# A change to a kernel

A Trainium2 kernel in Tile. Each change is traced through the code before it is run; then its result is given, and at the end why.

## The inputs

From the reference program:

~~~python
D_MODEL = 1024
BATCH = 1
SEQ = 1024
DEPTH = 2
N_MIXERS = 2
CONV_WIDTH = 3
HEAD_DIM = 64
N_Q_HEADS = D_MODEL // HEAD_DIM
N_KV_HEADS = 4
GROUP = N_Q_HEADS // N_KV_HEADS
WINDOW = 128
BLOCK = 128
D_FF = ((8 * D_MODEL // 3 + 255) // 256) * 256
QKV_WIDTH = (N_Q_HEADS + 2 * N_KV_HEADS) * HEAD_DIM
N_CONV_LAYERS = (DEPTH + 1) // 2
N_ATTN_LAYERS = DEPTH // 2
EPS = 1e-6
kernel_name = "hybrid_shortconv_swa_sink_alibi_swiglu"
_drawn_inputs = setup_inputs
def setup_inputs(seed: int = 0) -> dict:
    key = jax.random.key(seed)
    ks = jax.random.split(key, 14)
    f32 = jnp.float32
    d = D_MODEL
    def w(k, shape, fan_in):
        return jax.random.normal(k, shape, f32) * (fan_in ** -0.5)
    return {
        "x": jax.random.normal(ks[0], (BATCH, SEQ, d), f32),
        "conv_w_in": w(ks[1], (N_CONV_LAYERS, d, 3 * d), d),
        "conv_w": w(ks[2], (N_CONV_LAYERS, CONV_WIDTH, d), CONV_WIDTH),
        "conv_w_out": w(ks[3], (N_CONV_LAYERS, d, d), d),
        "attn_w_qkv": w(ks[4], (N_ATTN_LAYERS, d, QKV_WIDTH), d),
        "attn_q_gain": 1.0 + 0.05 * jax.random.normal(ks[5], (N_ATTN_LAYERS, HEAD_DIM), f32),
        "attn_k_gain": 1.0 + 0.05 * jax.random.normal(ks[6], (N_ATTN_LAYERS, HEAD_DIM), f32),
        "attn_sinks": 0.5 * jax.random.normal(ks[7], (N_ATTN_LAYERS, N_Q_HEADS), f32),
        "attn_w_o": w(ks[8], (N_ATTN_LAYERS, N_Q_HEADS * HEAD_DIM, d), N_Q_HEADS * HEAD_DIM),
        "norm_mixer": 1.0 + 0.05 * jax.random.normal(ks[9], (DEPTH, d), f32),
        "norm_ffn": 1.0 + 0.05 * jax.random.normal(ks[10], (DEPTH, d), f32),
        "ffn_w_gate_up": w(ks[11], (DEPTH, d, 2 * D_FF), d),
        "ffn_w_down": w(ks[12], (DEPTH, D_FF, d), D_FF),
    }
def setup_inputs(seed=0):
    import zlib
    import numpy as np
    out = dict(_drawn_inputs(seed))
    spreads = {}
    factors = {'attn_q_gain': 6.288, 'attn_k_gain': 6.275, 'attn_sinks': 200.0}
    for name, (base, spread) in spreads.items():
        noise = np.random.default_rng([zlib.crc32(name.encode()), seed]).standard_normal(out[name].shape)
        drawn = base * np.exp(spread * noise) if base else spread * noise
        out[name] = __import__('jax').numpy.asarray(drawn.astype(out[name].dtype))
    for name, factor in factors.items():
        out[name] = (out[name] * factor).astype(out[name].dtype)
    return out
~~~

## The kernel

This version passes the check below. Parts that the changes do not touch are left out, as marked.

~~~python
import heapq
from collections import deque
from contextlib import ExitStack
from types import SimpleNamespace
import concourse.bass as bass
import concourse.tile as tile
from concourse import mybir
from concourse._compat import with_exitstack
F32 = mybir.dt.float32
F32R = mybir.dt.float32r
AF = mybir.ActivationFunctionType
ALU = mybir.AluOpType
P = 128
D = 1024
T = 1024
NK = D // P
NB = T // P
HD = 64
NH = 16
DFF = 2816
NF = DFF // P
NCONV = 3
# ... lines 23 to 30 stand in the diff
C_SINK = C_CONV + NCONV * NK
C_QG = C_SINK + NK
C_KG = C_QG + 1
C_INVS = C_KG + 1
C_NEGS = C_INVS + NH
C_ONES = C_NEGS + NK
C_HALF = C_ONES + 1
C_ID = C_HALF + 2
C_DIST = C_ID + P
# ... lines 40 to 51 stand in the diff
KINDS = 7
SUMS = {2: 3, 3: 0, 5: 2, 6: 1}
GROUP = 4
HALF = T // 2
RING = 8
PAIRS = NF // 2
# ... lines 58 to 61 left out
def trunk_kernel(ctx: ExitStack, tc: tile.TileContext, xT, small, w_in, w_out, w_q, w_v, w_o, w_gu, w_dn, out):
# ... lines 63 to 67 left out
    def slot(tag, shape=(P, D), dtype=F32, bufs=1):
        uid[0] += 1
        return sb.tile(list(shape), dtype, tag=tag, name=f"{tag}_{uid[0]}", bufs=bufs)
    def pair_slot(tag):
        return slot(tag, (P, 2, D), F32R)
    def bank(tag):
        uid[0] += 1
        return pm.tile([P, 512], F32, tag=tag, name=f"{tag}_{uid[0]}", bufs=4 if tag == "acc" else 1)
    def plain(ap):
        return ap.bitcast(F32)
    class Weights:
        def __init__(self, tags=None):
            self.tags = tags
            self.raw = slot(tags[0]) if tags else slot("WR", bufs=2)
            self.hi = self.lo = None
        def alloc(self):
            if self.tags:
                self.hi, self.lo = (slot(t, dtype=F32R) for t in self.tags[1:])
                return
            self.hi = slot("WH", dtype=F32R, bufs=2)
            self.lo = slot("WL", dtype=F32R, bufs=2)
        def load(self, src, k0, n):
            c = slice(k0 * P, (k0 + n) * P)
            nc.sync.dma_start(self.raw[:, c].rearrange("p (k c) -> p k c", c=P), src)
        def load_pairs(self, src, k0, n):
            c = slice(k0 * P, (k0 + n) * P)
            p = slice(k0 // 2 * P, (k0 + n + 1) // 2 * P)
# ... lines 95 to 98 left out
        def split(self, k0, n, hi_eng, lo_eng):
            c = slice(k0 * P, (k0 + n) * P)
            if self.hi is None:
# ... lines 102 to 130 left out
    def product(ps, w, operands, n=None):
# ... lines 132 to 145 left out
        slot(tag, bufs=2)
# ... lines 147 to 150 left out
    X = [slot(f"X{k}") for k in range(NK)]
    ident = cst[:, C_ID : C_ID + P]
# ... lines 153 to 156 left out
    def finish_x(stage, m, first, hi_eng=act, ss_eng=pool, parts=1):
# ... lines 158 to 195 left out
        ps = bank("P3")
# ... lines 197 to 200 left out
    def token_r_rows():
        ss = state["ss"]
        one = slot("s0", (P, P), F32R)
        dve.memset(plain(one), 1.0)
        hi, lo = slot("G3", dtype=F32R), slot("G4", dtype=F32R)
# ... lines 206 to 225 left out
        ps = Acc()
# ... lines 227 to 231 left out
    def conv_layer(follow):
# ... lines 233 to 247 left out
        ps = bank("P3")
# ... lines 249 to 278 left out
        at = line.at
        line.end = -2 * 18 * MM
# ... lines 281 to 283 left out
        rows = [None, None]
# ... lines 285 to 300 left out
        for u in (0, 2):
            dst = [out_sums[i, u : u + 2][:, :, 0 : 4 * P] for i in range(4)]
            parts = [[w_out[2 * (u + i) + r][:, c] for i in (0, 1)] for r in (0, 1) for c in (0, 1)]
# ... lines 304 to 308 left out
        units, bank_at, ring_granule = tools.units, tools.bank_at, tools.ring_granule
# ... lines 310 to 336 left out
        def keep(name, ps, tag, t):
            it = {}
            def copy(i):
                if not it:
                    it["x"] = slot(tag)
                act.copy(it["x"][:, halves[i]], ps.half(i))
# ... lines 343 to 352 left out
        def part(p, odd, h):
            return lambda: X[2 * p + odd][:, halves[h]]
        def t2(p):
            def get():
                if p // 2 not in T2:
                    T2[p // 2] = slot("WL", (P, 2, HALF), bufs=2)
                return T2[p // 2][:, p % 2]
# ... lines 360 to 574 left out
        C_OF = {0: (0, 0), 1: (0, 0), 2: (0, 1), 3: (1, 1), 4: (1, 0), 5: (1, 1), 6: (0, 1)}
# ... lines 576 to 580 left out
        def out_product(u, k):
# ... lines 582 to 587 left out
            odd, h = C_OF[k]
            return get, 2 * u + odd, h
        def lead_in(done):
# ... lines 591 to 647 left out
            for k in range(1, KINDS):
                for u in range(GROUP):
                    get, m, h = out_product(u, k)
                    t = line.end
# ... lines 652 to 655 left out
                    else:
                        add_out(get, m, h, t + 0.05, ALU.subtract if k in (4, 6) else ALU.add)
                        done(h, m, t)
                if k == 4:
                    begin1 = line.end
            return begin1, line.end, s + 34.7
# ... lines 662 to 679 left out
                ("A2", "A3"),
                ("A4", "A5"),
            ),
        )
# ... lines 684 to 689 stand in the diff
    lo_half, hi_half = slice(0, HALF), slice(HALF, T)
    class Line:
        def __init__(self):
            self.end = 0.0
            self.parts = []
            self.heap = []
            self.n = 0
        def at(self, t, f, *args):
            self.n += 1
            heapq.heappush(self.heap, (t, self.n, f, args))
        def work(self, n, f, *args):
            self.parts.append((self.end, f, args))
            self.end += n * MM
# ... lines 703 to 706 left out
        def run(self):
            for t, f, args in self.parts:
# ... lines 709 to 711 left out
    def sums_of(a11, a12, a21, a22, s2, s3, s1, s4):
        return [
            lambda: dve.tensor_tensor(s3, a11, a21, ALU.subtract),
            lambda: dve.tensor_tensor(s2, a22, s3, ALU.subtract),
            lambda: dve.tensor_tensor(s4, a12, s2, ALU.subtract),
# ... lines 717 to 725 left out
    def added_sums(dst, parts, line, t, gap):
        def copy(i):
            if isinstance(parts[i], list):
                for j, part in enumerate(parts[i]):
                    nc.sync.dma_start(dst[i][j], part)
            else:
                nc.sync.dma_start(dst[i], parts[i])
        def add(to, of):
            nc.gpsimd.dma_start(dst[to], dst[of], accum_op=ALU.add)
        for i in range(4):
            line.at(t + 0.5 * gap * i, copy, i)
        for i, (to, of) in enumerate(((0, 2), (2, 3), (3, 0), (1, 3))):
            line.at(t + gap * (2.5 + i), add, to, of)
    def first_added_sums(layer, line, t, gap):
        tile_ = first_sums[layer]
        for u in (0, 2):
            dst = [tile_[i, u : u + 2][:, :, 0 : 4 * P] for i in range(4)]
            parts = [w_gu[layer, r * NF + u : r * NF + u + 2][:, :, c] for r, c in ((0, 0), (0, 1), (1, 0), (1, 1))]
# ... lines 744 to 749 left out
        raw = it["raw"]
# ... lines 751 to 760 left out
    def split_steps(out_hi, out_lo, raw, lo_eng=dve):
# ... lines 762 to 765 left out
    def split_steps_of_minus(out_hi, out_lo, raw, lo_eng=dve):
# ... lines 767 to 770 left out
    def scheme(line, ring_tags, before=None):
        at = line.at
        units = {}
        def rooms(tags):
# ... lines 775 to 805 left out
        def granule_work(it, n, ops_of, j, bank_of, start, stop):
            for e in range(n):
                def three(e=e):
# ... lines 809 to 814 left out
                    last = stop and e == n - 1
# ... lines 816 to 830 left out
            def get():
                if (u, name) not in units:
                    units[u, name] = bank(tag)
                return units[u, name]
            return get
        return SimpleNamespace(
            units=units,
            rooms=rooms,
# ... lines 839 to 861 left out
    def channel_mixer(layer, next_stage, src_of, operands, raw_tags, extra_tags, keep_tags, slots, begin_with=(), first_w=None, line=None, lead_in=None, before=None, follow=None):
        line = line or Line()
        at = line.at
# ... lines 865 to 870 left out
        units, rooms, ring, ring_room = tools.units, tools.rooms, tools.ring, tools.ring_room
# ... lines 872 to 906 left out
        def tail_part(h, m, ks):
# ... lines 908 to 911 left out
            for k in ks:
                def three(k=k):
                    hi, lo = w()
# ... lines 915 to 979 left out
            dve.scalar_tensor_tensor(X[m][:, c], X[m][:, c], g, units["rows", h], ALU.mult, ALU.mult)
# ... lines 981 to 1022 left out
        for odd in (0, 1):
# ... lines 1024 to 1218 left out
        def next_operand(m, h, t):
# ... lines 1220 to 1225 left out
            def lo():
# ... lines 1227 to 1230 left out
        def down_product(u, k, granules):
# ... lines 1232 to 1236 left out
            for g in granules:
                n = min(4, PAIRS - 4 * g)
                c = slice(4 * g * P, (4 * g + n) * P)
                last = 4 * g + n == PAIRS
# ... lines 1241 to 1287 left out
        for m in range(GROUP):
            dst = [down_sums[layer][m][i][:, 0 : PAIRS * P] for i in range(4)]
            parts = [w_dn[layer, 2 * m + r][:, c] for r in (0, 1) for c in (0, 1)]
            added_sums(dst, parts, line, steady_begins + 75.0 * m, 9.0)
        if layer == 0:
            first_added_sums(1, line, begin + 10.0, 18.0)
            for i, (u, n) in enumerate(((0, 2), (2, 2), (KEYS_AS_PAIR, 1))):
                dst = [q_sums[s, u : u + n][:, :, 0 : 4 * P] for s in range(4)]
                parts = [w_q[e, u : u + n][:, :, r] for e in (0, 1) for r in (0, 1)]
# ... lines 1297 to 1303 left out
        def load_hidden(k, i, t, t_split):
# ... lines 1305 to 1315 left out
            def lo():
# ... lines 1317 to 1351 left out
    def attention_layer():
        line = yield
        at = line.at
# ... lines 1355 to 1396 left out
        def operand_sums(p, tags, t):
            s = {}
            even, odd = 2 * p, 2 * p + 1
# ... lines 1400 to 1403 left out
                    s["tiles"] = [slot(tag, (P, 2, 2, HALF), F32R) for tag in tags]
# ... lines 1405 to 1425 left out
            def lo(i):
                dve.tensor_tensor(s["t"][i][:, 1], s["raw"][i], plain(s["t"][i][:, 0]), ALU.subtract)
            def store_one(i):
                nc.gpsimd.dma_start(q_ops[p, i], plain(s["t"][i]).rearrange("p j c -> p (j c)"))
            def store(i):
                dst = q_ops[p, 2 * i : 2 * i + 2].rearrange("k p c -> p k c")
                nc.gpsimd.dma_start(dst, plain(s["tiles"][i]).rearrange("p k j c -> p k (j c)"))
            at(t, first)
            for n, i in enumerate((0, 2, 1, 3)):
                at(t + 0.7 + 0.7 * n, sum_, i)
                at(t + 1.45 + 0.7 * n, hi, i)
                at(t + 3.5 + 0.7 * n, lo, i)
            for i in (0, 1) if len(tags) == 2 else range(4):
                at(t + 6.4, store if len(tags) == 2 else store_one, i)
        def project_v(q):
            ps = []
            for i in range(4):
                if i % 2 == 0:
                    pb = bank("acc")
                ps.append(pb[:, (i % 2) * 256 : (i % 2) * 256 + 256])
                t = slice((4 * q + i) * P, (4 * q + i + 1) * P)
                for k in range(NK):
                    wh, wl = it["wv"][k // 4]
                    c = slice((k % 4) * 256, (k % 4) * 256 + 256)
# ... lines 1450 to 1453 left out
        def keep_v(q, pair):
            if pair == 0:
                v.append(slot(f"A{4 + q}", (P, 4, NKV, 2, HD), F32R))
            two = []
            for i in (2 * pair, 2 * pair + 1):
                src = it["v", q][i].rearrange("p (g d) -> p g d", d=HD)
                rb = it["r"][:, 4 * q + i : 4 * q + i + 1]
                two.append((v[q][:, i, :, 0, :], v[q][:, i, :, 1, :], src, rb))
            for hi, lo, src, rb in two:
                act.activation(hi, src, AF.Copy, scale=rb)
            for hi, lo, src, rb in two:
                dve.scalar_tensor_tensor(lo, src, rb, plain(hi), ALU.mult, ALU.subtract)
        kz = {}
        def spread(eng, wide, y):
            copy = act.copy if eng is act else eng.tensor_copy
            copy(wide.rearrange("p (b h d) -> p b h d", b=4, h=2), y.unsqueeze(3).to_broadcast([P, 4, 2, HD]))
        def turn_blocks(pb, wide):
            for b in range(4):
                t = slice(b * P, (b + 1) * P)
                pe.transpose(pb[:, t], wide[:, t], ident)
        def scale_rows(raw, wide, q, pb):
            turn_blocks(pb, wide)
            c = slice(q * 512, q * 512 + 512)
            dve.tensor_tensor(raw[:, c], raw[:, c], pb, ALU.mult)
# ... lines 1478 to 1488 stand in the diff
                    it[name] = Weights()
                    nc.sync.dma_start(it[name].raw.rearrange("p (k c) -> p k c", k=n), src)
                at(t, f)
            def split_v(q):
                raw = it["wv", q].raw
                hi, lo = (slot(f"G{8 + 2 * i + q}", dtype=F32R) for i in (0, 1))
                dve.tensor_copy(hi, raw)
                dve.tensor_tensor(lo, raw, plain(hi), ALU.subtract)
                it.setdefault("wv", []).append((hi, lo))
# ... lines 1498 to 1503 stand in the diff
            operand_sums(0, ("A2", "A3"), t - 4.6)
            operand_sums(1, ("A0", "A1"), t + 1.5)
            operand_sums(2, ("A4", "A5"), t + 8.0)
            def mean():
                ps = bank("P3")
                for b in range(NB):
                    c = slice(b % 4 * P, (b % 4 + 1) * P)
                    pe.matmul(ps[:, b : b + 1], state["ss", b // 4][:, c], ones, start=True, stop=True)
                it["ps"] = ps
            def token_rows():
                m = slot("rs_m", (P, NB))
                it["r"], it["eps"] = slot("r", (P, NB)), slot("eps_r", (P, NB))
                dve.tensor_scalar(m, it["ps"][:, 0:NB], 1.0 / D, EPS, ALU.mult, ALU.add)
                dve.tensor_scalar(it["eps"], m, EPS, None, ALU.mult)
                rsqrt(it["r"], m, (P, NB))
            def part(g, e, i):
                if g not in kz:
                    kz[g] = pair_slot(f"A{g}"), pair_slot(f"A{g + 2}")
                hi, lo = kz[g]
                raw = key_raw[g]
                rows, rest = (slice(x * HD, (x + 1) * HD) for x in (e, 1 - e))
                if i == 0:
                    act.copy(hi[rows, e, :], raw[rows, :])
                elif i == 1:
                    dve.tensor_copy(hi[rest, e, :], raw[rows, :])
                elif i == 2:
                    eng = dve if (g, e) == (0, 0) else pool
                    eng.tensor_tensor(lo[rows, e, :], raw[rows, :], plain(hi[rows, e, :]), ALU.subtract)
                else:
                    act.copy(lo[rest, e, :], plain(lo[rows, e, :]))
            it["part"] = part
            def project_values(q):
                def f():
                    it["v", q] = project_v(q)
                line.work(51, f)
            project_values(0)
            line.work(4, mean)
            at(line.end + 0.05, token_rows)
            project_values(1)
            operand_sums(3, ("G8", "G10", "G9", "G11"), line.end + 0.1)
            first_pairs()
        Q = {}
        O = {}
        sums = {}
# ... lines 1548 to 1553 stand in the diff
        seq = [(KEYS_AS_PAIR, k) for k in KEY_ORDER] + [(u, k) for u in range(NK // 2) for k in QUERY_ORDER]
        n_first = 2 * KINDS
        rooms = {}
        even_raw = {}
        last_raw = {}
        def pair_rooms():
            wr = slot("WR", (P, 2, 4 * P), bufs=2)
            rooms["held"] = slot("WR", (P, 2, HALF), bufs=2)
            rooms["spare"] = slot("WH", (P, 2, HALF), F32R, bufs=2)
            rooms["odd"] = slot("WH", bufs=2)
            wl = [slot("WL", (P, 2, 4 * P), F32R, bufs=2) for _ in range(2)]
            g0 = slot("G0", (P, 2, 4 * P))
            rooms["raws"] = [x[:, i] for x in (wr, g0) for i in (0, 1)]
            rooms["grans"] = wl + [rooms["spare"], slot("G2", (P, 2, 4 * P), F32R)]
            rooms["banks"] = [bank(f"P{i}") for i in range(3)]
        def raw_room(j):
            return rooms["raws"][j % 4 if j < n_first else j % 2]
        def gran_room(j):
            return rooms["grans"][j % 4 if j < n_first - 1 else 2 if j == n_first - 1 else j % 2]
# ... lines 1573 to 1580 left out
        def split_granule(j, hi_eng=dve, lo_eng=pool):
            g, raw = gran_room(j), raw_room(j)
            act.copy(g[:, 0], raw) if hi_eng is act else hi_eng.tensor_copy(g[:, 0], raw)
            lo_eng.tensor_tensor(g[:, 1], raw, plain(g[:, 0]), ALU.subtract)
        def bank_of(u, k):
            four = rooms["banks"]
            return four[2] if k in (4, 5, 6) else four[(u + 1) % 2 if k != 1 else u % 2]
        def raw_of_even(u):
            name = "key" if u == KEYS_AS_PAIR else "query"
            if name not in even_raw:
                even_raw[name] = slot("G1" if u == KEYS_AS_PAIR else "G7")
                if u == KEYS_AS_PAIR:
                    key_raw[0] = even_raw[name]
            return even_raw[name]
# ... lines 1595 to 1601 stand in the diff
            if not last_raw:
                both = slot("XS7", (P, 2, D))
                last_raw[0] = both[:, 0], both[:, 1]
            return last_raw[0]
        def finish(u, k, soon):
            held = lambda i: rooms["held"][:, i]
            even = lambda h: raw_of_even(u)[:, halves_of[h]]
            odd = lambda h: raw_of_odd(u)[0][:, halves_of[h]]
            ps = lambda: bank_of(u, k)
            if k == 0:
                soon(lambda: act.copy(held(1), ps()))
            if k == 5:
                soon(lambda: act.activation(held(0), ps(), AF.Copy, scale=-1.0))
            if k == 2:
                soon(lambda: act.copy(even(1), ps()))
# ... lines 1617 to 1620 left out
            if k == 3:
                soon(lambda: act.activation(odd(0), ps(), AF.Copy, scale=-1.0))
                soon(lambda: dve.tensor_tensor(odd(1), held(0), ps(), ALU.subtract))
            if k == 4:
                soon(lambda: dve.tensor_tensor(odd(0), odd(0), ps(), ALU.subtract))
        def part_of_x(k, p):
            return xs[2 * p + (k != 0)][:, :, halves_of[k == 6]]
        def three(j, p, x):
            u, k = seq[j]
            ps, g = bank_of(u, k), gran_room(j)
            c = slice(p * P, (p + 1) * P)
            begin, end = k in (0, 1, 4, 5) and p == 0, p == NK // 2 - 1
            for i, (w, b) in enumerate(((0, 0), (0, 1), (1, 0))):
                pe.matmul(ps, g[:, w, c], x[:, b, :], start=begin and i == 0, stop=end and i == 2, skip_group_check=True)
                yield
        def first_pairs():
# ... lines 1637 to 1639 left out
            def squares(g, h):
                if h == 0:
                    s["side", g] = slot(f"G{5 + g}")
                c = halves_of[h]
                act.activation(s["side", g][:, c], key_raw[g][:, c], AF.Square)
            def stats(g):
                s["st", g] = bank("P3")
                head_stats(s["st", g], s["side", g], 0, NB)
# ... lines 1648 to 1654 left out
            def wide(g, q):
# ... lines 1656 to 1661 left out
                dve.scalar_tensor_tensor(raw, raw, qkg, s["rows"], ALU.mult, ALU.mult)
# ... lines 1663 to 1681 left out
            for j in range(n_first):
                begins[j] = line.end
                u, k = seq[j]
                for p in range(NK // 2):
# ... lines 1686 to 1692 left out
                    if (j, p) in ((11, 3), (12, 0), (12, 1), (12, 2)):
                        line.work(1, first.stats, {(11, 3): 4, (12, 0): 6, (12, 1): 0, (12, 2): 2}[j, p], 2)
                    if (j, p) == (12, 2):
                        for d, f in ((0.1, first.mean), (0.5, first.guess), (0.9, first.newton), (1.2, first.wide0), (2.9, first.wide1)):
                            at(line.end + d, f)
                    if p == 1 and j == 13:
                        line.work(2, first.rows0)
                t = line.end
# ... lines 1701 to 1709 left out
                if j == 9:
                    for i, d in enumerate((0.7, 0.06, 1.6, 3.1)):
                        at(t + d, it["part"], 0, 0, i)
# ... lines 1713 to 1733 left out
            pos["free"] = "P3"
            t = line.end
            at(t - 0.5, first.hi0)
            at(t - 0.5, first.hi1)
            at(t - 0.3, first.lo0)
            at(t - 0.3, first.lo1)
            for pair in (0, 1):
# ... lines 1741 to 1752 stand in the diff
                if "st" not in t:
                    t["st"] = bank(pos["free"])
                for b in range(b0, b0 + n, 2):
                    head_stats(t["st"], t["side"][b // 4][:, b % 4 * P : (b % 4 + 2) * P], b, 2)
# ... lines 1757 to 1763 left out
            def halves(e):
                rows = [slice(0, HD), slice(HD, P)]
                return rows[e], rows[1 - e]
            def raw_half(h, rows):
                return t["raw"][rows, h * 512 : h * 512 + 512].rearrange("p (s q) -> p s q", q=SUB)
# ... lines 1769 to 1775 stand in the diff
                q = Q[i][h]
                eng.tensor_tensor(q[rest, :, e, :], raw_half(h, rows), plain(q)[rows, :, e, :], ALU.subtract)
            rows_of = lambda h: scale_rows(t["raw"], t["side"][h], h, bank(pos["free"]))
            wide_of = lambda h: spread(pool, t["side"][h], t["y"][:, 4 * h : 4 * h + 4, :])
            if steps:
                shared = lambda h: spread(act, t["side"][h], t["y"][:, 4 * h : 4 * h + 4, :])
# ... lines 1782 to 1818 left out
            ):
                for f in fs:
                    plan(d + later, f)
        def key_blocks(b):
            return [1] if b == 0 else [0, 1]
        def sub_keys(b, sub):
            s = 2 * b + sub
            k0 = max(s - 2, 0) * SUB
# ... lines 1827 to 1833 stand in the diff
                kc = slice(k0, k0 + n)
                q = Q[i][b // 4][:, (2 * b + sub) % 8].rearrange("p e q -> p (e q)")
                pe.matmul(ps[:, sub, 0:n], q, hi[:, g, kc], start=True, stop=False)
                pe.matmul(ps[:, sub, 0:n], q, lo[:, g, kc], start=False, stop=True)
# ... lines 1838 to 1851 stand in the diff
                    u["ps"][:, sub, 0:n],
                    dist[:, KEYS - n :],
                    cst[:, C_NEGS + i : C_NEGS + i + 1],
                    sinks[:, i : i + 1],
# ... lines 1856 to 1859 left out
                u["live"].append(live)
                u["mx"].append(mx)
        def exponents(i, b):
            u = S[i, b]
            if i % 2 == 0 and b % 4 == 0:
                sums[i // 2, b // 4] = slot("den", (P, 8, 2), bufs=3)
            for sub in (0, 1):
                live = u["live"][sub]
# ... lines 1868 to 1919 stand in the diff
                t = least[p, h]
                tiles = sinks[:, 2 * p : 2 * p + 2]
                pool.tensor_tensor(t, t, tiles.unsqueeze(1).to_broadcast([P, 8, 2]), ALU.subtract)
                act.activation(t, t, AF.Exp)
                pool.tensor_tensor(sums[p, h], sums[p, h], t, ALU.add)
            def wide():
# ... lines 1926 to 1928 left out
                it["wide"] = slot("s1", (P, HALF))
                spread(pool, it["wide"], d[:, 4 * k : 4 * k + 4, :])
            def rows():
                it["ps"] = bank(pos["free"])
                turn_blocks(it["ps"], it["wide"])
            def scale():
                c = slice(k * 2 * P, (k + 1) * 2 * P)
                o = O[p, h][:, :, c].rearrange("p e (s q) -> p s e q", q=SUB)
                dve.tensor_tensor(o, o, it["ps"].rearrange("p (s e q) -> p s e q", s=4, q=SUB), ALU.mult)
            return wide, rows, scale, sink
        due = {}
        divisions = {}
        for p in range(NK // 2):
            for h in (0, 1):
# ... lines 1943 to 1956 stand in the diff
        def plan(d, f):
            agenda.setdefault(pos["step"] + d, []).append(f)
        def planned_early():
            for f in agenda.pop(pos["step"] - 0.5, []):
                f()
        def planned():
            for f in agenda.pop(pos["step"], []):
                f()
            pos["step"] += 1
        def step(work, full=True):
# ... lines 1967 to 1972 stand in the diff
                pos["piece"] += 1
# ... lines 1974 to 1981 stand in the diff
                "H": lambda: at(2, turn_hi),
                "L": lambda: at(2, turn_lo),
                "P": piece,
                "k": planned_early,
                "K": planned,
            }
            for c in ORDER:
                calls[c]()
        o_split = {}
        def split_o(i, tag, d):
            o_split[i] = pair_slot(tag)
            for h in (0, 1):
                hi, lo = split_o_half(i, h, pool)
                plan(d + h, hi)
                plan(d + h + 0.5, lo)
        def split_o_half(i, h, lo_eng):
            hi, lo = (o_split[i][:, j, h * HALF : h * HALF + HALF] for j in (0, 1))
            raw = lambda: O[i // 2, h][:, i % 2, :]
            return (
                lambda: act.copy(hi, raw()),
                lambda: lo_eng.tensor_tensor(lo, raw(), plain(hi), ALU.subtract),
            )
        early = list(range(EARLY))
        late = list(range(EARLY, NK))
        def soon(f):
            plan(-0.5 if pos["piece"] == 0 else 0, f)
# ... lines 2008 to 2010 left out
        def room(n):
            if n >= 4 and n < 8:
                if n not in first_rooms:
                    first_rooms[n] = slot(("G8", "G10", "G11", "G9")[n - 4], (P, 2, HALF), F32R)
                return first_rooms[n]
            r = n if n < 4 else (n - 8) % 5
            return xs[2 * r][:, :, hi_half] if r < 4 else rooms["spare"]
        def load_operand(n):
            if n < len(loads):
                k, p = loads[n]
                src = q_ops[p, STREAMED.index(k)].rearrange("p (j c) -> p j c", c=HALF)
                nc.sync.dma_start(plain(room(n)), src)
# ... lines 2023 to 2029 left out
        def work_of_pairs():
            n = 0
            for j in range(n_first, len(seq)):
# ... lines 2033 to 2036 left out
                for p in range(NK // 2):
# ... lines 2038 to 2040 left out
                    for i in range(3):
                        next(steps)
                        n += 1
                        if i == 2 and streamed:
                            after_use(used["n"])
                            used["n"] += 1
# ... lines 2047 to 2056 stand in the diff
        yield
        E = mybir.EngineType
        with tc.manual_schedule(engines={E.PE, E.Activation, E.DVE, E.Pool, E.SP}):
            rooms["banks"] = [bank("acc") for _ in range(4)]
# ... lines 2061 to 2073 stand in the diff
            run(work)
            pos["values"] = None
            j = len(seq)
            w = SimpleNamespace(hi=gran_room(j)[:, 0], lo=gran_room(j)[:, 1])
            todo = [late[0], late[1]]
            free = ["XS4", "XS7"]
            first_w = {}
            for m in range(NK):
                acc = Acc()
                work = product(acc, w, o_split, len(early))
                for k in range(len(early)):
# ... lines 2085 to 2090 stand in the diff
                        for t, tag in ((NK - 2, "XS0"), (NK - 1, "XS2")):
                            o_split[t] = pair_slot(tag)
                            for i, f in enumerate(split_o_half(t, 0, dve)):
                                plan(0.5 + i, f)
                        both = slot("WR", (P, 2, len(late) * P), bufs=2)
                        for t, tag in enumerate(("WH", "WL")):
                            raw = both[:, t]
                            nc.sync.dma_start(raw.rearrange("p (k c) -> p k c", c=P), w_o[t][:, len(early) :, :])
# ... lines 2099 to 2111 stand in the diff
        begin_with = []
        for e in (0, 1):
            wide, rows, scale = divisions[NK // 2 - 1, 1, e]
            hi, lo = split_o_half(NK - 2 + e, 1, dve)
            begin_with += [(0.0 + 2.7 * e, wide), (2.6 + 2.5 * e, rows), (2.6 + 2.5 * e, scale), (6.5 + 1.2 * e, hi), (7.5 + 1.2 * e, lo)]
# ... lines 2117 to 2150 left out
def _small(inp):
    import numpy as np
    f = np.float32
    def cols(v):
        return v.reshape(-1, P).T
    c = np.zeros((P, C_END), f)
    gains = [inp["norm_mixer"][0], inp["norm_ffn"][0], inp["norm_mixer"][1], inp["norm_ffn"][1]]
    for s, g in enumerate(gains):
# ... lines 2159 to 2177 left out
    rows = np.arange(NH * HD).reshape(NH, HD)
# ... lines 2179 to 2194 left out
def kernel(**inputs):
# ... lines 2196 to 2200 left out
    args = [
        nc.dram_tensor(f"in_{n}", arrays[n].shape, mybir.dt.from_np(arrays[n].dtype), kind="ExternalInput").ap()
        for n in _NAMES
    ]
    args.append(nc.dram_tensor("out_0", (D, T), F32, kind="ExternalOutput").ap())
# ... lines 2206 to 2209 left out
~~~

## The check

Each version is built for the chip and then run in the instruction-level simulator with its race detector on. The run must end, and the outputs must be finite and agree with the reference within bounds. A version can fail by a data race, a semaphore race, a deadlock, NaN or inf, wrong values, a read of memory that it has not written, or a refusal by the build. The simulator fills memory that was never written with NaN and refuses most reads of bytes that still belong to an earlier tile. Tile gives a tile its slot at its first write; tiles of one tag take their slots in the order in which the code first writes them, while other ready work may be reordered; a deadlock over slots is found when the kernel is built. The race detector takes semaphore waits and drains, with what follows from them, as order. Queue order serves between TensorE's matmuls and transposes, except in the row-tile case below; on another engine it does not order a compute instruction's write after an earlier compute instruction's read, whatever the distance. It also counts as data races, when nothing orders them, two engines on one PSUM bank and 32-partition quadrant, reads included; two matmuls from different row tiles of one tiling mode into one bank and quadrant; and two Pool instructions in which different Q7 cores both read or both write the same 16 partitions, the cores being counted from each operand's start partition. A wait on an engine's compute instruction covers its earlier compute instructions. Most reads of SBUF or PSUM bytes last written under another tensor's name are refused, padding included.

## Change 1, to the kernel above

~~~diff
--- before.py
+++ after.py
@@ -23,8 +23,7 @@
 EPS = 1e-6
 MASKED = -1e30
 NKV = 4
-TILES = [0, 2, 1, 3, 4, 6, 5, 7]
-HEADS = [2 * i + e for i in TILES for e in range(2)]
+HEADS = list(range(NH))
 SLOPES = [2.0 ** (-8.0 * (h + 1) / NH) for h in HEADS]
 C_GAIN = 0
 C_CONV = C_GAIN + 4 * NK
@@ -40,12 +39,12 @@
 SUB = P // 2
 KEYS = 3 * SUB
 C_END = C_DIST + KEYS
-LAG = 4
+LAG = 6
 QUERY_ORDER = (0, 5, 2, 6, 1, 3, 4)
 KEY_ORDER = (0, 1, 5, 2, 6, 3, 4)
 KEYS_AS_PAIR = 4
 STREAMED = (5, 2, 3, 4)
-ORDER = "SPTMEDkPHLVOPK"
+ORDER = "vSPVTMEDkoPHLOPK"
 EARLY = 4
 REST = 2
 WARM = 9
@@ -684,6 +683,7 @@
     q_sums = tc.dram_tile((4, GROUP + 1, P, 5 * P), F32, name="s4")
     q_ops = tc.dram_tile((4, 4, P, D), F32, name="q_ops")
     xres = [tc.dram_tile((P, T), F32, name=f"xres{m}") for m in range(NK)]
+    x_aside = {m: tc.dram_tile((P, T), F32, name=f"x_aside{m}") for m in range(NK - 3, NK)}
     first_sums = [tc.dram_tile((4, GROUP, P, 5 * P), F32, name=f"s1_{l}") for l in range(2)]
     down_sums = [[tc.dram_tile((4, P, (PAIRS + 1) * P), F32, name=f"s2_{l}_{u}") for u in range(GROUP)] for l in range(2)]
     hidden = [[tc.dram_tile((KINDS, 2, P, HALF), F32, name=f"h_{l}_{i}") for i in range(SLOTS)] for l in range(2)]
@@ -1478,11 +1478,14 @@
         s_bufs = []
         def score_buffers():
             g2 = slot("G2")
-            s_bufs.append(slot("s0", (P, 2, 2 * P)))
-            s_bufs.extend(g2[:, h * 512 : h * 512 + 512].rearrange("p (e c) -> p e c", e=2) for h in (0, 1))
+            s_bufs.append(slot("s0", (P, 2 * KEYS)))
+            s_bufs.extend(g2[:, h * 512 : h * 512 + 2 * KEYS] for h in (0, 1))
             for s in s_bufs:
-                pool.memset(s[:, 0, KEYS:], 0.0)
-                pool.memset(s[:, 1, 0:SUB], 0.0)
+                pool.memset(s[:, KEYS : KEYS + SUB], 0.0)
+        def last_x_back():
+            for m in x_aside:
+                X[m] = slot(f"X{m}")
+                nc.sync.dma_start(X[m], x_aside[m])
         def keys_and_values():
             def load(name, src, n, t):
                 def f():
@@ -1498,6 +1501,8 @@
             t = begin
             at(t - 150.0, act.preload_act_table_set, "natural_log_exp_and_others")
             at(t - 20.0, constants)
+            for m in x_aside:
+                at(t + 9.0 + 2.0 * (m - NK + 3), lambda m=m: nc.sync.dma_start(x_aside[m], X[m]))
             for q in (0, 1):
                 load(("wv", q), w_v[:, 4 * q : 4 * q + 4, :], 4, t + (-14.0, -12.5)[q])
                 at(t + (-9.3, -6.6)[q], split_v, q)
@@ -1548,6 +1553,7 @@
         least = {}
         S = {}
         PT = {}
+        parts = {}
         PV = {}
         key_raw = {}
         halves_of = (lo_half, hi_half)
@@ -1595,7 +1601,7 @@
         def raw_of_odd(u):
             if u == KEYS_AS_PAIR:
                 if 1 not in key_raw:
-                    key_raw[1] = slot("G4")
+                    key_raw[1] = slot("X6")
                 return key_raw[1], None
             if u + 1 < NK // 2:
                 return rooms["odd"], None
@@ -1741,12 +1747,15 @@
                 at(t + 0.1, keep_v, 1, pair)
             for d, f in ((0, first.rows1), (1, first.hi2), (1.5, first.hi3), (2, first.lo2), (3, first.lo3)):
                 agenda.setdefault(d, []).append(f)
+        def q_tag(i, h):
+            crossed = ("G5", "G4") if i // 2 % 2 == 0 else ("G4", "G5")
+            return ("G3", crossed[0])[h] if i % 2 == 0 else (crossed[1], "G6")[h]
         def keep_q(i, raw_of, side=None, later=0, steps=False):
             t = {}
             def squares(h):
                 if "raw" not in t:
                     t["raw"] = raw_of()
-                    wide = slot(f"G{5 + i % 2}") if side is None else side
+                    wide = slot("X5" if i % 2 else q_tag(i, 1)) if side is None else side
                     t["side"] = [wide[:, h * 512 : h * 512 + 512] for h in (0, 1)]
                 act.activation(t["side"][h], t["raw"][:, h * 512 : h * 512 + 512], AF.Square)
             def stats_of(b0=0, n=NB):
@@ -1769,7 +1778,7 @@
             def part_hi(h, e):
                 rows, _ = halves(e)
                 if e == 0:
-                    Q.setdefault(i, []).append(slot(f"G{(3, 5)[h] + i % 2}", (P, 8, 2, SUB), F32R))
+                    Q.setdefault(i, []).append(slot(q_tag(i, h), (P, 8, 2, SUB), F32R))
                 act.copy(Q[i][h][rows, :, e, :], raw_half(h, rows))
             def part_lo(h, e, eng=pool):
                 rows, rest = halves(e)
@@ -1827,7 +1836,7 @@
             return k0, (s + 1) * SUB - k0
         def scores(i, b):
             hi, lo = kz[i // 4]
-            g = i % 2
+            g = i // 2 % 2
             ps = bank("P0").rearrange("p (e c) -> p e c", e=2)
             for sub in (0, 1):
                 k0, n = sub_keys(b, sub)
@@ -1838,14 +1847,14 @@
             S[i, b] = {"ps": ps}
         def maxima(i, b):
             u = S[i, b]
-            s = s_bufs[(i * NB + b) % 3]
+            s = s_bufs[units.index((i, b)) % 3]
             if i % 2 == 0 and b % 4 == 0:
                 least[i // 2, b // 4] = slot("mx", (P, 8, 2), bufs=2)
             u["s"], u["live"], u["mx"] = s, [], []
             for sub in (0, 1):
                 _, n = sub_keys(b, sub)
-                end = (3 + sub) * SUB
-                live = s[:, sub, end - n : end]
+                end = (1 + sub) * KEYS
+                live = s[:, end - n : end]
                 mx = least[i // 2, b // 4][:, (2 * b + sub) % 8, i % 2 : i % 2 + 1]
                 dve.tensor_tensor_reduce(
                     live,
@@ -1868,52 +1877,59 @@
                 den = sums[i // 2, b // 4][:, (2 * b + sub) % 8, i % 2 : i % 2 + 1]
                 act.activation(live, live, AF.Exp, bias=u["mx"][sub], scale=-1.0, accum_out=den)
         def turn(i, b):
-            s = S.pop((i, b))["s"]
-            own, pos["free"] = ("P1", "P3") if b % 2 else ("P3", "P1")
-            ps = bank(own).rearrange("p (k e c) -> p k e c", k=2, e=2)
-            for kb in key_blocks(b):
-                for e in range(2):
-                    pe.transpose(ps[:, kb, e, :], s[:, e, kb * P : (kb + 1) * P], ident)
-            PT[i, b] = ps
+            u = S.pop((i, b))
+            own, pos["free"] = ("P1", "P3") if i % 2 else ("P3", "P1")
+            ps = bank(own)
+            for blk in range(b == 0, 3):
+                c = slice(blk * P, (blk + 1) * P)
+                pe.transpose(ps[:, c], u["s"][:, c], ident)
+            PT[i, b] = ps.rearrange("p (k c) -> p k c", c=P)
+        def part_tag(p, b, lo):
+            if b % 2 == 0:
+                return ("G0", "G8" if p == NK // 2 - 1 else "X7")[lo]
+            return ("G9" if p == NK // 2 - 1 else "X6", "G1")[lo]
         def turn_hi(i, b):
-            ps = PT[i, b]
-            both = slot(f"G{b % 2}", (P, 2, 2, 2, P), F32R)
-            f = key_blocks(b)[0]
-            act.copy(both[:, 0, f:], ps[:, f:])
-            PT[i, b] = (ps, both)
+            p, e = i // 2, i % 2
+            if e == 0:
+                parts[p, b] = [slot(part_tag(p, b, l), (P, 3, 2, P), F32R) for l in (0, 1)]
+            f = int(b == 0)
+            act.copy(parts[p, b][0][:, f:, e, :], PT[i, b][:, f:3])
         def turn_lo(i, b):
-            ps, both = PT[i, b]
-            f = key_blocks(b)[0]
-            dve.tensor_tensor(both[:, 1, f:], ps[:, f:], plain(both[:, 0, f:]), ALU.subtract)
-        def values(i, b):
-            both = PT.pop((i, b))[1]
-            th, tl = both[:, 0], both[:, 1]
-            kbs = key_blocks(b)
-            g = 2 * (i // 4) + i % 2
-            ps = pos["values"] if b % 2 and pos["values"] else bank("P2")
-            ps = ps[:, 0 : 2 * P].rearrange("p (e c) -> p e c", e=2)
-            for n, kb in enumerate(kbs):
-                blk = b - 1 + kb
-                first, last = n == 0, n == len(kbs) - 1
-                vb = v[blk // 4][:, blk % 4, g].rearrange("p l d -> p (l d)")
-                pe.matmul(ps, vb, th[:, kb], start=first, stop=False)
-                pe.matmul(ps, vb, tl[:, kb], start=False, stop=last)
-            p = i // 2
-            if b == 0 and i % 2 == 0:
+            p, e = i // 2, i % 2
+            f = int(b == 0)
+            hi, lo = parts[p, b]
+            dve.tensor_tensor(lo[:, f:, e, :], PT.pop((i, b))[:, f:3], plain(hi)[:, f:, e, :], ALU.subtract)
+        def values(p, b, sub):
+            if sub == 0:
+                ps = pos["values"] if b % 2 and pos["values"] else bank("P2")
+                PV[p, b] = ps.rearrange("p (s e c) -> p s e c", s=2, e=2)
+                terms = [(b - 1, 0, slice(0, P)), (b, 1, slice(0, SUB))]
+            else:
+                terms = [(b, 2, slice(0, P)), (b - 1, 1, slice(SUB, P))]
+                if pos["n"] > NU:
+                    PV[p, b, 1] = bank("P0").rearrange("p (s e c) -> p s e c", s=2, e=2)
+            terms = [t for t in terms if t[0] >= 0]
+            ps = PV.get((p, b, sub), PV[p, b])[:, sub]
+            todo = [(blk, k, rows, part) for blk, k, rows in terms for part in parts[p, b]]
+            for n, (blk, k, rows, part) in enumerate(todo):
+                vb = v[blk // 4][rows, blk % 4, p].rearrange("p l d -> p (l d)")
+                pe.matmul(ps, vb, part[rows, k], start=n == 0, stop=n == len(todo) - 1)
+            if b == 0 and sub == 0:
                 if p < 2:
                     for h in (0, 1):
                         O[p, h] = slot(f"G{8 + 2 * p + h}", (P, 2, HALF))
                 else:
                     both = slot(("A2", "XS6")[p - 2], (P, 2, 2, HALF))
                     O[p, 0], O[p, 1] = both[:, 0], both[:, 1]
-            PV[i, b] = ps
         def keep_o(i, b):
-            ps = PV.pop((i, b))
             rows = slice((i % 2) * HD, (i % 2 + 1) * HD)
             o = O[i // 2, b // 4][rows, :, (b % 4) * P : (b % 4 + 1) * P].rearrange("p e (s q) -> p s e q", q=SUB)
-            ps = ps.rearrange("p s (e q) -> p s e q", q=SUB)
-            act.copy(o, ps[0:HD])
-            dve.tensor_tensor(o, ps[HD:P], o, ALU.add)
+            own = PV.get((i // 2, b, 1))
+            for s in (slice(0, 2),) if own is None else (slice(0, 1), slice(1, 2)):
+                ps = own if own is not None and s.start else PV[i // 2, b]
+                ps = ps[:, s, i % 2].rearrange("p s (e q) -> p s e q", q=SUB)
+                act.copy(o[:, s], ps[0:HD])
+                dve.tensor_tensor(o[:, s], ps[HD:P], o[:, s], ALU.add)
         def divide_steps(p, h, k):
             it = {}
             def sink():
@@ -1943,14 +1959,14 @@
                 for k in (0, 1):
                     *steps, sink = divide_steps(p, h, k)
                     divisions[p, h, k] = wide, rows, scale = steps
-                    n = 16 * p + 16 + 6 * h + 2 * k
+                    n = 16 * p + (18 + 4 * h if p < NK // 2 - 1 else 13 + 10 * h) + 2 * k
                     if k == 0:
                         due.setdefault(n - 4, []).append(sink)
                     due.setdefault(n - 2, []).append(wide)
                     due.setdefault(n, []).extend([rows, scale])
         for n in due:
             due[n].sort(key=lambda f: f.__name__ == "wide")
-        units = [(i, b) for i in range(NK) for b in range(NB)]
+        units = [(2 * p + e, b) for p in range(NK // 2) for b in range(NB) for e in range(2)]
         NU = len(units)
         pos = {"n": -LAG, "step": 0, "free": "P1", "piece": 0, "values": None}
         agenda = {}
@@ -1967,6 +1983,13 @@
             n = pos["n"]
             pos["n"] += full
             at = lambda d, f: f(*units[n - d]) if full and 0 <= n - d < NU else None
+            def value(d, sub):
+                if full and 0 <= n - d < NU and (n - d) % 2 == 0:
+                    i, b = units[n - d]
+                    values(i // 2, b, sub)
+            def rest(d, e):
+                if (n - d) % 2 == e:
+                    at(d, keep_o)
             pos["piece"] = 0
             def piece():
                 next(work, None)
@@ -1974,8 +1997,10 @@
             calls = {
                 "S": lambda: at(0, scores),
                 "T": lambda: at(2, turn),
-                "V": lambda: at(3, values),
-                "O": lambda: at(3, keep_o),
+                "v": lambda: value(5, 0),
+                "V": lambda: value(6, 1),
+                "o": lambda: rest(6, 0),
+                "O": lambda: rest(5, 1),
                 "M": lambda: at(0, maxima),
                 "E": lambda: at(1, exponents),
                 "D": lambda: [f() for f in due.pop(n, [])] if full else None,
@@ -2047,10 +2072,10 @@
                         if i == 2 and p == NK // 2 - 1:
                             finish(u, k, soon)
                             if k == 1:
-                                keep_q(2 * u, lambda u=u: raw_of_even(u))
+                                keep_q(2 * u, lambda u=u: raw_of_even(u), later=1)
                             if k == 4:
                                 raw, side = raw_of_odd(u)
-                                keep_q(2 * u + 1, lambda raw=raw: raw, side, later=3 if u + 1 < NK // 2 else 2)
+                                keep_q(2 * u + 1, lambda raw=raw: raw, side, later=-0.5)
                         if n % 7 in (2, 4, 5, 0):
                             yield
         keys_and_values()
@@ -2061,13 +2086,13 @@
             pos["values"] = rooms["banks"][3]
             for n in (5, 6, 7):
                 load_operand(n)
-            for d, g, e in ((2, 0, 1), (5.5, 1, 0), (7, 1, 1)):
+            for d, g, e in ((3, 0, 1), (5.5, 1, 0), (7, 1, 1)):
                 for i, dd in enumerate((0, 0, 1.5 if g == 0 else 1, 4.5 if g == 0 else 3)):
                     plan(d + dd, lambda g=g, e=e, i=i: it["part"](g, e, i))
-            keep_q(1, lambda: rooms["odd"], later=4)
+            keep_q(1, lambda: rooms["odd"], later=-1)
             work = work_of_pairs()
             for _ in range(NB * (NK - 2)):
-                for i, n in ((0, 36), (1, 39), (2, 41), (3, 43)):
+                for i, n in ((0, 34), (1, 37), (2, 39), (3, 41)):
                     if pos["n"] == n:
                         split_o(i, ("A0", "XS1", "XS3", "XS5")[i], 0)
                 step(work)
@@ -2085,6 +2110,8 @@
                     if m + 1 < NK and k == 0:
                         w_next = Weights()
                         w_next.load(w_o[m + 1][:, 0 : len(early), :], 0, len(early))
+                    if m == 2 and k == 0:
+                        last_x_back()
                     if todo and pos["n"] >= 2 * NB * (todo[0] // 2 + 1) + 8:
                         split_o(todo.pop(0), free.pop(0), 0)
                     if m == NK - 1 and k == 0:
@@ -2099,13 +2126,13 @@
                             first_w[t] = {"w": slot(tag, (P, 2, len(late) * P), F32R, bufs=2)}
                             for i, f in enumerate(split_steps(first_w[t]["w"][:, 0], first_w[t]["w"][:, 1], raw)):
                                 plan(1 + t + 0.5 * i, f)
-                    step(work, full=(k != REST or m in (2, 5)) and pos["n"] < NU + 3)
+                    step(work, full=(k != REST or m in (1, 2, 4, 5, 6)) and pos["n"] < NU + 5)
                     if m + 1 < NK and k in (1, 2):
                         w_next.split(2 * (k - 1), 2, act, pool)
                 run(work)
                 plan(0, lambda m=m, acc=acc: add_x(m, acc))
                 w = w_next
-            assert pos["n"] == NU + 3 and not todo
+            assert pos["n"] == NU + 5 and not todo
             while agenda:
                 planned_early()
                 planned()
~~~

### Trace

1. Hunks in order.
- `HEADS` becomes identity. `LAG` goes 4→6. `ORDER` gains `v` and `o`.
- DRAM tiles `x_aside` for X5..X7, stores at `t + 9.0...`, and `last_x_back` at m == 2.
- Score buffers become 384 columns wide, with a zeroed strip at 192:256.
- `key_raw[1]` moves from G4 to X6. `q_tag` assigns G3..G6. The odd side buffer is X5.
- `scores` uses `g = i // 2 % 2`.
- `turn` makes three 128-column transposes. `parts` are (P,3,2,P) on G0, X7, X6, G1, G8, G9.
- `values` works per pair and per sub, with 64-row matmuls, and uses P0 near the end. `keep_o` reads two subs.
- Due times, `units` order, `later` values, `split_o` steps and the tail counts change.

2. Head mapping. Tile i holds heads 2i and 2i+1, so its key/value head is i // 2. `kz[i // 4]` with g = i // 2 % 2 gives 2*(i//4) + i//2%2 = i//2, and `v[...][rows, blk % 4, p]` uses p = i//2. The layouts agree. The host permutation is in lines left out. The printed slopes follow `HEADS`.

3. Score columns. For b ≥ 1, sub 0 fills 0:192 (all of block b-1, first half of b). Sub 1 fills 192:384 (second half of b-1, all of b). The transposed blocks are: 0 = b-1 for sub 0; 1 = rows 0:64 first half of b for sub 0, rows 64:128 second half of b-1 for sub 1; 2 = b for sub 1. The `terms` lists name exactly these, with `vb` on the same rows. Every key is counted once.

4. b = 0: is anything unwritten read? Sub 0 has n = 64, columns 128:192; sub 1 has n = 128, columns 256:384. Block 1 also reads 192:256. `pool.memset(s[:, KEYS : KEYS + SUB], 0.0)` covers it the first time; later it holds finite leftovers. Those land in rows 64:128 of k=1, and `t[0] >= 0` drops that term. `parts[:, 0]` is unwritten and unread, since sub 0 then uses only (0, 1, rows 0:64).

5. Shapes. A part is 3*2*128*4 = 3072 bytes, within a 4096-byte tag. g2 slices end at 384 and 896, below 1024. `ps[:, sub]` is 256 columns of a 512-column bank.

6. Pipeline for pair start m: `turn_hi` at m+2 and m+3, `v` at m+5, `V` at m+6, then `o` and `O` in step m+6. The same part tags are rewritten by pair m+4 at its step m+6 in `H`, after `V` in `ORDER`. Score buffers: unit n+3 is written in `M` of the step whose `T` reads unit n+1; unit n was read one step before.

7. Do 64-row matmuls race? Sub 0 ends with rows 0:64; sub 1 ends with rows 64:128 in the same bank. Between them stand sub 1's full 128-row matmuls `(b, 2, slice(0, P))`, besides scores and transposes. The Trainium skill's PSUM page makes different row tiles of one tiling mode the hazard. The two tiles are never neighbours, and each reaches the other through a full-array matmul. Within one group only full and one half occur. The second `start=True` clears bits, not data, and sub 0 is already complete. Starts 0 and 64 are legal row positions.

8. Value banks. Even b uses P2, odd b `pos["values"]`. The loop has 48 steps, n = -6..41. Step 41 runs `v` for pair 36, which is p=2, b=2, on P2. The last odd pair, 34, was read at n=40, so the acc bank is quiet when `Acc` takes it. P0 serves sub 1 from n=64; the last scores are at n=63 with maxima in the same step. `keep_o` picks `own` only when `s.start` is 1.

9. Tail count. m=0 runs 42..44, m=1 45..48, m=2 49..52, m=3 53..55, m=4 56..59, m=5 60..63, m=6 64..67, m=7 68. pos["n"] becomes 69 = NU + 5, so the assert holds. The last pair, 62, has `V` at 68.

10. Due times. For p=2, h=1 keep_o ends at 52, scales are at 54 and 56; `split_o(4)` is called at n=56 and its copies stand in `K`, after `D`. For p=3, h=0: sink 57 (exponents end 56), scales 61 and 63 (keep_o ends 60). h=1: sink 67, wide at 69 is never reached, and `begin_with` does it. mx (2): least[p+1,0] at 16p+16 follows sink 16p+14. den (3): sums[p+1,1] at 16p+25 follows wide at 16p+18. Both fit.

11. X reuse. Stores of X5..X7 come before the first write of `key_raw[1]`, which follows both value projections. `key_raw[1]` is last read by part i=2 at step 8; X6 becomes a part at step 10. `last_x_back` is called before n=49, while parts[2,7] on X6 is used until 52. Its DMA waits on SP. The load for m=3 is already ahead of it, and the next SP load stands at m=3, so PE does not depend on SP meanwhile. X7's last reader is n=50. No cycle; `add_x(5)` comes later.

12. Q tags. `keep_q(2)` is called in step 11. Its side is G4, which Q[1][0] holds until scores(1,3) at n=7, step 13. `later=1` pushes the squares later; their base offset is left out. Q[3][0] on G5 must follow scores(0,7) at n=14 and precede scores(3,0) at n=17. For i=1, need and `later` both move five steps. For i=3 the margin becomes 8.5, above i=1's 8.

13. Does `later=-0.5` split a use of `bank(pos["free"])` across a `T`? The timetable of `keep_q` is left out, so this stays open. Turn parity per step is unchanged: i%2 = (n-2)%2, as b%2 was.

14. Other rooms. G8/G9 hold O[0] until split_o at n=34..39; p=3 parts start at n=50. split_o steps stay at 40, 43, 45, 47 after the LAG change. Half 1 of i=2 follows the scale at n=40 in `K`.

15. Weighing. No printed line shows a certain fault. The riskiest access is the pair of 64-row matmuls sharing a bank, closed by the full-row terms placed first in sub 1. What remains is slot timing in `keep_q`, which could be a deadlock at build. The forecast is a pass.

Verdict before the run: it passes the check (chance of passing: 75 in 100).

### Result

The version passed the check. It also gave the right result on a Trainium2 chip.

## Why change 1 passed

A near version failed with a data race:

~~~text
PsumBankConflict: PSUM bank conflict (core 0): PE WRITE(acc_1195_8419) and the earlier PE WRITE(acc_1195_8419) both use PSUM bank 3, partitions 0-31, and nothing orders them: the earlier instruction is PE instruction #4729 and engine PE is only synchronized with PE instructions through #4718. PSUM collision: two Tensor Engine matmuls from different row tiles (stationary operands at SBUF partitions 0 and 64, tiling mode 64x128) write the same PSUM bank quadrant (partitions 0-127 and 0-127) without ordering. The PE array runs different row tiles of one tiling mode concurrently; on trn2 this is NRT error 1004 (PSUM_COLLISION) at 4 or more fp32 columns per matmul and silently wrong sums at 1-2 c [cut]
~~~

From that version to this one (the hunks that bear on the fault; 3 others are left out):

~~~diff
--- before.py
+++ after.py
@@ -45,5 +45,5 @@
 KEYS_AS_PAIR = 4
 STREAMED = (5, 2, 3, 4)
-ORDER = "SPTMEDkoPHLVOPK"
+ORDER = "vSPVTMEDkoPHLOPK"
 EARLY = 4
 REST = 2
@@ -1907,6 +1907,8 @@
             else:
                 terms = [(b, 2, slice(0, P)), (b - 1, 1, slice(SUB, P))]
+                if pos["n"] > NU:
+                    PV[p, b, 1] = bank("P0").rearrange("p (s e c) -> p s e c", s=2, e=2)
             terms = [t for t in terms if t[0] >= 0]
-            ps = PV[p, b][:, sub]
+            ps = PV.get((p, b, sub), PV[p, b])[:, sub]
             todo = [(blk, k, rows, part) for blk, k, rows in terms for part in parts[p, b]]
             for n, (blk, k, rows, part) in enumerate(todo):
@@ -1921,10 +1923,12 @@
                     O[p, 0], O[p, 1] = both[:, 0], both[:, 1]
         def keep_o(i, b):
-            ps = PV[i // 2, b][:, :, i % 2]
             rows = slice((i % 2) * HD, (i % 2 + 1) * HD)
             o = O[i // 2, b // 4][rows, :, (b % 4) * P : (b % 4 + 1) * P].rearrange("p e (s q) -> p s e q", q=SUB)
-            ps = ps.rearrange("p s (e q) -> p s e q", q=SUB)
-            act.copy(o, ps[0:HD])
-            dve.tensor_tensor(o, ps[HD:P], o, ALU.add)
+            own = PV.get((i // 2, b, 1))
+            for s in (slice(0, 2),) if own is None else (slice(0, 1), slice(1, 2)):
+                ps = own if own is not None and s.start else PV[i // 2, b]
+                ps = ps[:, s, i % 2].rearrange("p s (e q) -> p s e q", q=SUB)
+                act.copy(o[:, s], ps[0:HD])
+                dve.tensor_tensor(o[:, s], ps[HD:P], o[:, s], ALU.add)
         def divide_steps(p, h, k):
             it = {}
@@ -1980,10 +1984,10 @@
             pos["n"] += full
             at = lambda d, f: f(*units[n - d]) if full and 0 <= n - d < NU else None
-            def value(d):
-                if full and 0 <= n - d < NU:
+            def value(d, sub):
+                if full and 0 <= n - d < NU and (n - d) % 2 == 0:
                     i, b = units[n - d]
-                    values(i // 2, b, i % 2)
+                    values(i // 2, b, sub)
             def rest(d, e):
-                if full and n % 2 == (d + e) % 2:
+                if (n - d) % 2 == e:
                     at(d, keep_o)
             pos["piece"] = 0
@@ -1994,7 +1998,8 @@
                 "S": lambda: at(0, scores),
                 "T": lambda: at(2, turn),
-                "V": lambda: value(4),
-                "O": lambda: rest(5, 0),
-                "o": lambda: rest(5, 1),
+                "v": lambda: value(5, 0),
+                "V": lambda: value(6, 1),
+                "o": lambda: rest(6, 0),
+                "O": lambda: rest(5, 1),
                 "M": lambda: at(0, maxima),
                 "E": lambda: at(1, exponents),
~~~

The delicate place is the two value products of a pair, which share one bank: `values(p, b, 0)` ends on rows 0:64 and `values(p, b, 1)` ends on rows 64:128. The message states the deciding rule, and the PSUM page agrees: different row tiles of one tiling mode in one bank and quadrant need ordering. The tensor page's in-order completion would suggest otherwise.

In `"vSPVTMEDkoPHLOPK"`, `v` precedes `S`. The next step's `S` reuses P0, so it waits for `maxima`. That in turn waited for scores issued after `v`, and a wait on an engine's compute instruction covers its earlier compute instructions. `V` comes after this `S`. From n = 64 there are no scores, so `if pos["n"] > NU` gives the second product its own P0 bank.

The near version ran `value(4)` after `S` in both steps. The second step's `S` therefore waited only on scores older than the first product. It also had no separate bank for the tail. Its message names stationary partitions 0 and 64 and an `acc` tile, likely `pos["values"]`, with PE synchronized only through #4718 and not #4729. Its terms already put the full-row matmuls first, and that did not help. If the tile is `pos["values"]`, the pair caught lay in the steady part, since `pos["values"] = None` stands before the tail; the message then does not test the tail.

The trace in hindsight. The forecast was right, but its main risk was closed by a wrong cause. Step 7 decided it. Its words "each reaches the other through a full-array matmul" are true of the issue order but give no order to the checker: the near version had the same terms and raced. Step 15 repeats this with "closed by the full-row terms placed first in sub 1". The true closers are the P0 wait chain from `v` before `S`, and the own P0 bank at n = 64, 66 and 68. Step 8 noted that bank without its purpose.

The counts of 48 steps, the tail 42 to 68, and the due times recount correctly. Steps 12 and 13 rested on left-out lines; the pass settles their doubts about slots and the free bank for this build.

To carry over: when two partial-row matmuls from different row tiles of one tiling mode write one PSUM bank and quadrant, find the semaphore wait or explicit drain between them that covers the first, in the steady loop and in the tail where its source stops, or give them separate banks; full-row matmuls issued between them are neither.
